# A change to a kernel

A Trainium2 kernel in raw Bass. Each change is traced through the code before it is run; then its result is given, and at the end why.

## The inputs

From the reference program:

~~~python
D_MODEL = 1024
BATCH = 1
SEQ = 256
DEPTH = 1
CHUNK = 64
N_META = 16
HEAD_DIM = 64
Q_BLOCK = 128
POOL_WINDOWS = (2, 4, 8, 16)
N_POOL_GROUPS = 4
POOL_WIDTH = D_MODEL // 4
POOL_GROUP = POOL_WIDTH // N_POOL_GROUPS
FOX_HEADS = (3 * D_MODEL // 8) // HEAD_DIM
FOX_WIDTH = FOX_HEADS * HEAD_DIM
SB_HEADS = (3 * D_MODEL // 8) // HEAD_DIM
SB_WIDTH = SB_HEADS * HEAD_DIM
MIX_WIDTH = POOL_WIDTH + FOX_WIDTH + SB_WIDTH
IN_WIDTH = POOL_WIDTH + 3 * FOX_WIDTH + FOX_HEADS + 3 * SB_WIDTH
IN_SPLITS = (
    POOL_WIDTH,
    POOL_WIDTH + FOX_WIDTH,
    POOL_WIDTH + 2 * FOX_WIDTH,
    POOL_WIDTH + 3 * FOX_WIDTH,
    POOL_WIDTH + 3 * FOX_WIDTH + FOX_HEADS,
    POOL_WIDTH + 3 * FOX_WIDTH + FOX_HEADS + SB_WIDTH,
    POOL_WIDTH + 3 * FOX_WIDTH + FOX_HEADS + 2 * SB_WIDTH,
)
D_FF = ((8 * D_MODEL // 3 + 255) // 256) * 256
EPS = 1e-6
D_MIX = D_MODEL
D_RWKV = D_MIX // 2
D_NSA = D_MIX - D_RWKV
RWKV_HEADS = D_RWKV // HEAD_DIM
NSA_KV_HEADS = 2
def setup_inputs(seed=0):
    out = dict(first_inputs(seed))
    for name, value in second_inputs(seed + 1).items():
        if name != "x":
            out[name + "_2"] = value
    return out
def setup_inputs(seed=0):
    import zlib
    import numpy as np
    out = dict(_drawn_inputs(seed))
    spreads = {}
    factors = {'norm1_g_2': 3.236,
     'rwkv_k_k_2': 46.632,
     'rwkv_k_a_2': 4.785,
     'rwkv_lnx_w_2': 55.032,
     'rwkv_lnx_b_2': 200.0,
     'nsa_pe_k_2': 92.756,
     'nsa_pe_v_2': 24.672,
     'norm2_g_2': 13.166,
     'norm_f_g_2': 22.39}
    for name, (base, spread) in spreads.items():
        noise = np.random.default_rng([zlib.crc32(name.encode()), seed]).standard_normal(out[name].shape)
        drawn = base * np.exp(spread * noise) if base else spread * noise
        out[name] = __import__('jax').numpy.asarray(drawn.astype(out[name].dtype))
    for name, factor in factors.items():
        out[name] = (out[name] * factor).astype(out[name].dtype)
    return out
~~~

## The kernel

This version passes the check below. Parts that the changes do not touch are left out, as marked.

~~~python
from contextlib import ExitStack
import numpy as np
import concourse.bass as bass
from concourse import mybir
P = 128
ALU = mybir.AluOpType
ACT = mybir.ActivationFunctionType
AX = mybir.AxisListType
F32 = mybir.dt.float32
F32R = mybir.dt.float32r
D = 1024
KT = D // P
SEQ = 256
META = 16
CTX = META + SEQ
HD = 64
# ... lines 17 to 21 left out
KS0, QS0, VS0, VF0, FL0, KF0, QF0, U0 = 0, 3, 6, 9, 12, 13, 16, 19
# ... lines 23 to 35 left out
NQH = GQA * KVH
# ... lines 37 to 46 left out
SLOTS = 4
# ... lines 48 to 57 left out
B_OUT2 = B_CMP + 4
B_UP2 = B_OUT2 + KT // 2
B_DOWN2 = B_UP2 + FT
T_IN1 = 0
T_OUT1 = T_IN1 + TILES1
T_UP1 = T_OUT1 + KT
T_DOWN1 = T_UP1 + 2 * FT
T_IN2 = T_DOWN1 + FT
T_OUT2 = T_IN2 + TILES2
T_UP2 = T_OUT2 + KT
T_DOWN2 = T_UP2 + 2 * FT
T_END = T_DOWN2 + FT
PHASES = ((T_IN1, B_IN1), (T_OUT1, B_OUT1), (T_UP1, B_UP1), (T_DOWN1, B_DOWN1), (T_IN2, B_IN2),
          (T_OUT2, B_OUT2), (T_UP2, B_UP2), (T_DOWN2, B_DOWN2), (T_END, None))
def phase_of(t):
    return next(n for n in range(len(PHASES) - 1) if t < PHASES[n + 1][0])
def place(t):
    t0, b0 = PHASES[phase_of(t)]
    return b0 + (t - t0) // 2, (t - t0) % 2
def freed(t):
    n = phase_of(t)
    k, layer = t - PHASES[n][0], n // 4
    if n % 4 == 0:
        return f"proj{layer + 1}_ready", k + 1
    if n % 4 == 1:
        return "out_ready", layer * KT + k + 1
    if n % 4 == 2:
        return ("gate_ready", "up_ready")[k % 2], layer * FT + k // 2 + 1
    return ("down_ready", (layer + 1) * KT) if k == FT - 1 else ("down_used", layer * (FT - 1) + k + 1)
NORMS = ("norm1", "norm_ff1", "norm3", "norm_ff2", "norm6")
# ... lines 88 to 94 stand in the diff
def shifted_upto(t):
    return sum(is_shifted(n) for n in range(t + 1))
def plain_upto(t):
    return t + 1 - shifted_upto(t)
def nth(name):
    return NORMS.index(name) + 1
def normed(name, k):
    return FEEDING.index(name) * KT + k + 1
def constant_tables():
    i = np.arange(P)
    c = {}
    c["ones"] = np.ones((P, P))
    c["eps"] = np.full((P, 1), EPS)
    c["one"] = np.ones((P, 1))
    c["ident"] = np.eye(P)
    c["neg_ones"] = -np.ones((P, P))
    c["neg_from"] = -(i[:, None] >= i[None, :]).astype(float)
    strict = i[:, None] < i[None, :]
    c["strict"] = strict.astype(float)
    c["strict_add"] = np.where(strict, 0.0, NEG)
    a = np.where(np.arange(META + P)[None, :] <= META + i[:, None], 0.0, NEG)
    b = np.where(np.arange(CTX)[None, :] <= META + P + i[:, None], 0.0, NEG)
    c["causal1"] = np.concatenate([a, b], 1)
    sel = np.zeros((P, HEADS1, P))
    for h in range(HEADS1):
        sel[h, h] = 1.0
    c["pick_head"] = sel.reshape(P, -1)
    c["head_ones"] = np.kron(np.eye(2), np.ones((HD, HD)))
    slopes = 2.0 ** (-8.0 * np.arange(1, NQH + 1) / NQH)
    k = np.arange(SEQ)
# ... lines 125 to 160 left out
VEC_WIDTHS = {
    "norm1": KT, "norm2": KT, "norm3": KT,
# ... lines 163 to 169 left out
def build_program(nc, xT, weights, consts, vecs, out):
    ctx = ExitStack()
    sems = {}
    def S(name):
        if name not in sems:
            sems[name] = ctx.enter_context(nc.semaphore(name))
        return sems[name]
# ... lines 177 to 180 left out
    with ctx:
# ... lines 182 to 184 left out
        res = sb("res", [P, KT, CTX])
        act_in = sb("act_in", [P, KT, CTX])
        yT = sb("yT", [P, KT, SEQ])
        flat = sb("scratch", [P, 5632])
        nrm = sb("nrm", [P, 2, CTX])
# ... lines 190 to 195 left out
        act_hi = parts("act_hi", [P, KT, CTX])
        act_lo = parts("act_lo", [P, KT, CTX])
# ... lines 198 to 202 left out
        ps = ctx.enter_context(nc.psum_tensor("ps", [P, 8, 512], F32))
        def C(name, parts=P):
            at, w = CONST_AT[name]
            return cst[0:parts, at:at + w]
        def V(name, j=0, n=1):
            at, _ = VEC_AT[name]
            return vec[:, at + j:at + j + n]
# ... lines 210 to 220 left out
        sq = act_in
# ... lines 222 to 229 left out
        heads_out = act_in[:, :, :].rearrange("p a b -> p (a b)")[:, 0:6 * SEQ].rearrange("p (t q) -> p t q", t=6)
# ... lines 231 to 235 left out
        proj, at = carve(0, TILES1, CTX)
# ... lines 237 to 263 left out
        act_flat = act_in[:, :, :].rearrange("p a b -> p (a b)")
# ... lines 265 to 305 left out
        def _(sp):
            half = KT * CTX // 2
            flat_res = res[:].rearrange("p k t -> p (k t)")
            sp.dma_start(flat_res[:, 0:half], xT[:, 0:half]).then_inc(S("x_landed_a"), 16)
            sp.dma_start(flat_res[:, half:2 * half], xT[:, half:2 * half]).then_inc(S("x_landed_b"), 16)
# ... lines 311 to 342 left out
        def _(pool):
            step = Steps(pool, "pool_steps")
            pool.wait_ge(S("norm_squares"), KT)
            pool.dma_start(cst[:, CONST_FIRST:CONST_W], consts[:, CONST_FIRST:CONST_W]).then_inc(S("tables_landed"), 16)
            pool.dma_start(vec[:, VEC_FIRST:VEC_W], vecs[:, VEC_FIRST:VEC_W]).then_inc(S("tables_landed"), 16)
            pool.wait_ge(S("normed"), normed("norm4", KT - 1))
# ... lines 349 to 353 left out
            signal(pool, pool.tensor_tensor(f0, lsum, f0, ALU.subtract), "decay_exclusive")
# ... lines 355 to 370 left out
            signal(pool, pool.tensor_tensor(r_raw, r_raw,
                                            V("r_k", 0, PAIRS).unsqueeze(2).to_broadcast([P, PAIRS, SEQ]), ALU.mult),
# ... lines 373 to 386 left out
            for level in range(2, LEVELS):
# ... lines 388 to 390 left out
                if level == 2:
                    pool.wait_ge(S("bonus_gated"), 1)
                    signal(pool, pool.tensor_tensor(gate_w, gate_w,
                                                    V("lnx_w", 0, PAIRS).unsqueeze(2).to_broadcast([P, PAIRS, SEQ]),
# ... lines 395 to 413 left out
        def _(pe):
# ... lines 415 to 418 left out
            def tile_products(dst, slot, n, first=None, order=range(KT)):
                for at, k in enumerate(order):
                    if first is not None:
                        pe.wait_ge(S("normed"), normed(first, at))
                    mm = part_products(dst, slot, k, act_hi[:, k, 0:n], act_lo[:, k, 0:n], at == 0, at == KT - 1)
# ... lines 424 to 426 left out
            def sum_squares(name, tokens):
                for k in range(KT):
                    pe.wait_ge(S("norm_squares"), (nth(name) - 1) * KT + k + 1)
                    mm = pe.matmul(ps[:, norm_bank(name), 0:tokens], C("ones"), sq[:, k, 0:tokens],
                                   start=(k == 0), stop=(k == KT - 1))
                mm.then_inc(S("norm_sums"), 1)
# ... lines 433 to 473 left out
            sum_squares("norm1", CTX)
            def half_of(h):
                return slice(HD * (h % 2), HD * (h % 2) + HD)
            def sb_logits(r):
                for j in range(2):
                    hs = half_of(j)
                    q = proj[hs, QS0 + r, META:CTX]
                    k = proj[hs, KS0 + r, :]
# ... lines 482 to 503 left out
            def fox_scores(r):
                for j in range(2):
                    h = 2 * r + j
                    hs = half_of(j)
                    q = proj[hs, QF0 + r, META:CTX]
                    k = proj[hs, KF0 + r, :]
# ... lines 510 to 537 left out
            for t in range(TILES1):
                if t == VF0 + 4:
                    pe.wait_ge(S("tables_landed"), 32)
                    pe.wait_ge(S("proj1_copied_a"), (VF0 + 3) // 2)
                    pe.wait_ge(S("proj1_copied_b"), (VF0 + 3) // 2)
                    for kt, (t0, nt) in enumerate(((META, P), (META + P, P), (0, META))):
                        for f in range(6):
                            mm = pe.transpose(ps[0:nt, 2 * kt + f // 4, (f % 4) * P:(f % 4 + 1) * P],
                                              proj[:, VS0 + f, t0:t0 + nt], C("ident"))
# ... lines 547 to 550 left out
                if t == TILES1 - 1:
                    pe.wait_ge(S("proj1_copied_a"), (U0 + 1) // 2)
                    pe.wait_ge(S("proj1_copied_b"), U0 // 2)
                    pe.wait_ge(S("decay_sums"), 1)
                    fox_scores(0)
                pe.wait_ge(S("w_split"), T_IN1 + t + 1)
                if t >= 2:
                    pe.wait_ge(S("proj1_copied_" + "ab"[t % 2]), (t - 2) // 2 + 1)
                tile_products(ps[:, 6 + t % 2, 0:CTX], (T_IN1 + t) % SLOTS, CTX,
                              "norm1" if t == 0 else None).then_inc(S("proj1_ready"), 1)
            pe.wait_ge(S("proj1_copied_a"), (TILES1 + 1) // 2)
            pe.wait_ge(S("proj1_copied_b"), TILES1 // 2)
# ... lines 563 to 577 left out
            for t in range(2):
                mm = pe.matmul(ps[:, 4 + t, 0:SEQ], V("pool_w", t * P, P), pool_s[:, 0, t, META:CTX],
# ... lines 580 to 600 left out
            sum_squares("norm_ff1", SEQ)
            feed_forward(1, T_UP1)
            for k in range(KT):
                pe.wait_ge(S("norm_squares"), (nth("norm3") - 1) * KT + k + 1)
                kw = dict(stop=(k == KT - 1), skip_group_check=True)
                pe.matmul(ps[:, 3, 0:SEQ], C("ones"), sq[:, k, 0:SEQ], start=(k == 0), **kw)
                mm = pe.matmul(ps[:, 3, SEQ:2 * SEQ], C("ones"), sq_gained[:, k, :], start=False, **kw)
            mm.then_inc(S("norm_sums"), 1)
# ... lines 609 to 626 left out
            def decay_and_rate():
                pe.wait_ge(S("lora_inputs"), 1)
                for f in range(PAIRS):
                    cs = slice((f % 2) * SEQ, (f % 2 + 1) * SEQ)
                    pe.matmul(ps[:, 2 + f // 2, cs], V("w2a2", f * P, P)[0:HD], lora_w, start=True, stop=True)
                    mm = pe.matmul(ps[:, 4 + f // 2, cs], V("w2a2", f * P, P)[HD:P], proj2[HD:P, WA0, :],
                                   start=True, stop=True)
                mm.then_inc(S("lora_products"), 1)
            def gates():
                pe.wait_ge(S("lora_inputs"), 2)
                for f in range(PAIRS):
                    mm = pe.matmul(ps[:, 6 + f // 2, (f % 2) * SEQ:(f % 2 + 1) * SEQ], V("g2", f * P, P), sdg,
# ... lines 639 to 841 left out
            def cmp_compressed():
                pe.wait_ge(S("cmp_vector"), 2)
                for q in range(2):
                    for g in range(KVH):
                        pe.matmul(ps[grp(g), 2, 0:CMP_PAD], V("cmp_w2k", q * HD, HD),
                                  hid_f[:, q, g * CMP_PAD:(g + 1) * CMP_PAD], start=(q == 0), stop=(q == 1),
                                  skip_group_check=True)
                for g in range(KVH):
                    for q in range(2):
                        mm = pe.matmul(ps[0:CMP_PAD, 2, P + g * HD:P + (g + 1) * HD],
                                       hid_f[:, 2 + q, g * CMP_PAD:(g + 1) * CMP_PAD],
                                       V("cmp_w2v", q * HD, HD), start=(q == 0), stop=(q == 1), skip_group_check=True)
# ... lines 854 to 912 left out
            sum_squares("norm_ff2", SEQ)
# ... lines 914 to 916 left out
        def _(act):
            step = Steps(act, "scalar_steps")
            act.preload_act_table_set("natural_log_exp_and_others")
            def norm_root(name, src_ready, n, src, tokens, ahead=()):
                for k in range(KT):
                    act.wait_ge(S(src_ready[k // 4] if name == "norm1" else src_ready), n if name == "norm1" else n - KT + k + 1)
                    act.activation(sq[:, k, 0:tokens], src[:, k, :], ACT.Square).then_inc(S("norm_squares"), 1)
                for t in ahead:
                    split_hi(t)
                act.wait_ge(S("norm_squares"), nth(name) * KT)
                act.wait_ge(S("norm_sums"), nth(name))
                step(act.activation(nrm[:, 0, 0:tokens], ps[:, norm_bank(name), 0:tokens], ACT.Ln,
                                    bias=C("eps"), scale=1.0 / D))
                signal(act, act.activation(nrm[:, 1, 0:tokens], nrm[:, 0, 0:tokens], ACT.Exp, scale=-0.5),
                       "norm_root", nth(name))
            def split_hi(t, i=None, per_step=0):
                b, half = place(t)
                step = 0 if i is None else i
                if half == 0 or t in (T_IN1,):
                    act.wait_ge(landed[b % RING], step * (16 * per_step // (2 * RING)) + 16 * (b // RING + 1))
                if t >= SLOTS:
                    name, n = freed(t - SLOTS)
                    act.wait_ge(S(name), n if i is None else i * (per_step // (2 if name in ("gate_ready", "up_ready")
                                                                              else 1)) + n)
                act.activation(w_hi[:, t % SLOTS].rearrange("p k c -> p (k c)"),
                               ring[:, b % RING, half].rearrange("p k c -> p (k c)"), ACT.Copy)\
                    .then_inc(S("w_rounded"), 1)
            def round_tiles(n, tokens, src, tiles=range(KT)):
                for k in tiles:
                    if n is not None:
# ... lines 947 to 956 stand in the diff
                step(act.activation(sb_nlm, ps[0:META, 2:4, 0:SEQ], ACT.Abs))
                act.activation(sb_nl, sb_nl, ACT.Exp, scale=-1.0)
                step(act.activation(sb_nlm, sb_nlm, ACT.Exp, scale=-1.0))
# ... lines 960 to 970 stand in the diff
                    step(act.activation(fl_t[0:6, 1, :], fl_t[0:6, 0, :], ACT.Abs))
                    step(act.activation(fl_t[0:6, 1, :], fl_t[0:6, 1, :], ACT.Exp, scale=-1.0))
                    signal(act, act.activation(fl_t[0:6, 1, :], fl_t[0:6, 1, :], ACT.Ln, bias=C("one", 6)),
                           "forget_log")
                if t == VF0 + 7:
                    sb_logarithms(0)
            act.wait_ge(S("tables_landed"), 32)
            def fox_exps(r):
                act.wait_ge(S("fox_max"), r + 1)
                for j in range(2):
                    for t, (c0, nk) in enumerate(((0, META + P), (META + P, CTX))):
                        ins = act.activation(s_row[:, j, c0:c0 + nk], s_row[:, j, c0:c0 + nk], ACT.Exp,
                                             bias=mx[:, t, j:j + 1], accum_out=den[:, t, j:j + 1])
                signal(act, ins, "fox_exps", r + 1)
            for r in range(3):
                fox_exps(r)
                act.wait_ge(S("sb_sums"), r + 1)
                if r > 0:
                    act.wait_ge(S("sb_out"), r)
                act.activation(sb_pT, ps[:, 0:2, 0:384], ACT.Exp)
                signal(act, act.activation(sb_pTm, ps[0:META, 2:4, 0:SEQ], ACT.Exp), "sb_weights", r + 1)
                act.wait_ge(S("fox_turned"), r + 1)
                if r > 0:
                    act.wait_ge(S("fox_out"), r)
                act.activation(fox_pT, ps[:, 4:6, 0:384], ACT.Copy)
                signal(act, act.activation(fox_pTm, ps[0:META, 6, :].rearrange("p (h q) -> p h q", h=2), ACT.Copy),
                       "fox_weights", r + 1)
                if r < 2:
                    sb_logarithms(r + 1)
            for n, (t0, t1) in enumerate(((0, 5), (5, 6))):
# ... lines 1001 to 1005 left out
                signal(act, act.activation(hsq[:, t0:t1, :], heads_out[:, t0:t1, :], ACT.Square), "head_squares",
                       n + 1)
            round_tiles_after = (("pool_y", 1, 0, 2), ("heads_y", 1, 2, 7), ("heads_y", 2, 7, 8))
            for n, (t0, t1) in enumerate(((0, 5), (5, 6))):
# ... lines 1010 to 1012 left out
                step(act.activation(dst, src, ACT.Ln, bias=C("eps"), scale=1.0 / HD))
                signal(act, act.activation(dst, dst, ACT.Exp, scale=-0.5), "head_root", n + 1)
            def feed_forward(layer, t_up):
                def one(j, i=None):
# ... lines 1017 to 1020 left out
                    split_hi(t_up + 2 * j + SLOTS, i, 2 * UNROLL)
                    act.wait_ge(S("gate_kept"), step + (at + 1))
                    act.activation(sig[:, m, :], sig[:, m, :], ACT.Exp, scale=-1.0).then_inc(own, 1)
                    act.wait_ge(own, step * 2 + (2 * at + 1))
                    act.activation(sig[:, m, :], sig[:, m, :], ACT.Ln, bias=C("one")).then_inc(own, 1)
                    act.wait_ge(own, step * 2 + (2 * at + 2))
                    act.activation(sig[:, m, :], sig[:, m, :], ACT.Exp, scale=-1.0).then_inc(S("sigmoid"), 1)
                    split_hi(t_up + 2 * j + 1 + SLOTS, i, 2 * UNROLL)
                    act.wait_ge(S("hid_full"), step + (at + 1))
                    if i is None:
                        dst = hid_hi[:, j, :]
                    else:
                        dst = hid_hi[:, bass.ds(i * UNROLL + j, 1), :].rearrange("p o t -> p (o t)")
                    act.activation(dst, sig2[:, m, :], ACT.Copy).then_inc(S("hid_rounded"), 1)
                one(0)
                one(1)
                with act.Fori(0, (FT - 2) // UNROLL) as i:
                    for u in range(UNROLL):
                        one(2 + u, i)
                t_down = t_up + 2 * FT
                ahead = down_ahead(layer)
                split_hi(t_down + SLOTS)
                with act.Fori(0, (ahead - 1) // UNROLL) as i:
                    for u in range(UNROLL):
                        split_hi(t_down + SLOTS + 1 + u, i, UNROLL)
                for d in range(1 + (ahead - 1) // UNROLL * UNROLL, ahead):
                    split_hi(t_down + SLOTS + d)
            for name, n, k0, k1 in round_tiles_after:
                act.wait_ge(S(name), n)
                round_tiles(None, SEQ, yT, MIXER_ORDER[1][k0:k1])
# ... lines 1051 to 1057 stand in the diff
                act.activation(sq[:, k, 0:SEQ], res[:, k, META:CTX], ACT.Square)
                act.activation(sq_gained[:, k, :], res[:, k, META:CTX], ACT.Square, scale=V("norm3", k))\
                    .then_inc(S("norm_squares"), 1)
            split_hi(T_IN2 + SLOTS - 1)
            act.wait_ge(S("norm_squares"), nth("norm3") * KT)
            act.wait_ge(S("norm_sums"), nth("norm3"))
            step(act.activation(nrm[:, 0, 0:SEQ], ps[:, 3, 0:SEQ], ACT.Ln, bias=C("eps"), scale=1.0 / D))
            act.activation(nrm[:, 1, 0:SEQ], nrm[:, 0, 0:SEQ], ACT.Exp, scale=-0.5)
            signal(act, act.activation(nrm[:, 0, 0:SEQ], nrm[:, 0, 0:SEQ], ACT.Exp, scale=-1.0), "norm_root",
                   nth("norm3"))
# ... lines 1068 to 1074 stand in the diff
                act.wait_ge(S("proj2_plain"), plain_upto((KC0, VC0)[x]))
                for g in range(KVH):
                    for q in range(2):
                        full = proj2[HD * g:HD * (g + 1), (KC0, VC0)[x], q:q + 255]
                        view = bass.AP(full.tensor, full.offset, [full.ap[0], [2, CMP_PAIRS], [CMP_STRIDE, N_CMP]])
                        act.activation(blk[HD * q:HD * (q + 1), x, :, g * CMP_PAD:g * CMP_PAD + N_CMP], view, ACT.Copy)
                act.activation(blk[:, x, :, N_CMP], V(("pe_k", "pe_v")[x], 0, CMP_PAIRS), ACT.Copy)\
                    .then_inc(S("blk_gathered"), 1)
            def keep(n, bank, dst):
                act.wait_ge(S("tokens_turned"), n)
                act.activation(dst.rearrange(flat3), ps[:, bank:bank + 2, :].rearrange("p a b -> p (a b)"), ACT.Copy)\
                    .then_inc(S("tokens_kept"), 1)
            one = "p j t -> p (j t)"
            for t in range(TILES2):
                act.wait_ge(S("proj2_ready"), t + 1)
                if is_shifted(t):
                    k = shifted_upto(t) - 1
                    if k >= 2:
                        act.wait_ge(S("shifted"), k - 1)
                    act.activation(shift_buf[:, k % 2, 1:1 + SEQ], ps[:, t % 2, 0:SEQ], ACT.Copy, scale=V("mu", t))\
                        .then_inc(S("shift_scaled"), 1)
                elif t == GL0:
                    act.activation(proj2[0:24, t, :], ps[0:24, t % 2, 0:SEQ], ACT.Sigmoid).then_inc(S("proj2_plain"), 1)
                else:
                    if t >= 21:
                        act.activation(hsb[:, t - 21, :], ps[:, t % 2, SEQ:2 * SEQ], ACT.Copy)
                    act.activation(proj2[:, t, :], ps[:, t % 2, 0:SEQ], ACT.Copy,
                                   scale=HD ** -0.5 if Q0 <= t < Q0 + 4 else 1.0).then_inc(S("proj2_plain"), 1)
                if t + SLOTS < TILES2:
                    split_hi(T_IN2 + t + SLOTS)
# ... lines 1105 to 1111 left out
                if t in (1, 2):
                    for f in range(PAIRS):
                        ins = act.activation((f0, f2)[t - 1][:, f, :],
                                             ps[:, 2 * t + f // 2, (f % 2) * SEQ:(f % 2 + 1) * SEQ], ACT.Sigmoid,
                                             bias=V(("w0", "a0")[t - 1], f))
                    signal(act, ins, "lora_sigmoids", t)
                if t == 3:
                    act.wait_ge(S("lora_products"), 2)
                    signal(act, act.activation(gate_w.rearrange(one), ps[:, 6:8, :].rearrange("p a b -> p (a b)"),
                                               ACT.Copy), "gates_kept", 1)
                if K0 <= t < K0 + 4:
                    j = t - K0
                    act.wait_ge(S("shifted"), shifted_upto(t))
                    act.activation(scr[:, j, :], proj2[:, t, :], ACT.Square, scale=V("k_k", j))\
                        .then_inc(S("key_squares"), 1)
                if t == 4:
                    act.wait_ge(S("lora_products"), 3)
                    signal(act, act.activation(branch.rearrange("p t n -> p (t n)"), ps[:, 2, 0:48], ACT.Copy),
                           "gates_kept", 2)
                    act.preload_act_table_set("natural_log_exp_and_others")
                if t == 5:
                    act.wait_ge(S("one_minus"), 1)
                    for j in range(PAIRS):
                        ins = act.activation(knew[:, j, :], f2[:, j, :], ACT.Identity, scale=V("k_a", j),
                                             bias=om_ka[:, j:j + 1])
                    signal(act, ins, "key_factor")
                if t == 6:
                    act.wait_ge(S("decay_scanned"), 1)
                    act.activation(p_inv, lsum, ACT.Exp, scale=DECAY).then_inc(S("decay_powers"), 1)
                    act.activation(p_inc, lsum, ACT.Exp, scale=-DECAY).then_inc(S("decay_powers"), 1)
                    act.wait_ge(S("decay_exclusive"), 1)
                    act.activation(p_exc, f0, ACT.Exp, scale=-DECAY).then_inc(S("decay_powers"), 1)
                if t == 7:
                    act.wait_ge(S("key_sums_kept"), 1)
                    step(act.activation(scr, scr, ACT.Ln))
                    signal(act, act.activation(scr, scr, ACT.Exp, scale=-0.5), "key_root")
# ... lines 1148 to 1153 left out
                if t >= 15 and t % 2:
# ... lines 1155 to 1158 left out
                    act.activation(pb.rearrange(flat3), ps[:, 2:4, :].rearrange("p a b -> p (a b)"), ACT.Copy)\
# ... lines 1160 to 1171 left out
            def nsa_exps(u):
                act.wait_ge(S("nsa_max"), u + 1)
                for g in range(KVH):
                    for t, (c0, n) in enumerate(((0, P), (P, SEQ))):
                        row = s_nsa[:, u % 2, g, c0:c0 + n]
                        ins = act.activation(row, row, ACT.Exp, scale=-1.0, bias=mx_n[:, u % 2, t, g:g + 1],
# ... lines 1178 to 1180 left out
            signal(act, act.activation(vt_nsa.rearrange("p b t c -> p (b t c)"), ps[:, 3, :], ACT.Copy), "nsa_values")
            act.wait_ge(S("cmp_vector"), 1)
            step(act.activation(gel, gel, ACT.Exp, scale=-GELU))
            step(act.activation(gel, gel, ACT.Ln, bias=C("one")))
            signal(act, act.activation(gel, gel, ACT.Exp, scale=-1.0), "cmp_scalar", 1)
            nsa_exps(0)
            act.wait_ge(S("inverse_used"), 2)
            signal(act, act.activation(w1t.rearrange(flat3), ps[:, 6:8, :].rearrange("p a b -> p (a b)")[:, 0:768],
                                       ACT.Copy), "w1_kept")
            act.wait_ge(S("cmp_products"), 2)
            act.activation(kcmp, ps[:, 2, 0:CMP_PAD], ACT.Copy)
            signal(act, act.activation(vcmp, ps[0:CMP_PAD, 2, P:2 * P], ACT.Copy), "cmp_scalar", 2)
            def output_root(cp):
# ... lines 1194 to 1196 left out
                step(act.activation(y_rs, ps[:, 2, :], ACT.Ln, bias=C("gn_eps"), scale=1.0 / HD))
                signal(act, act.activation(y_rs, y_rs, ACT.Exp, scale=-0.5), "y_root", cp + 1)
            def output_squares(cp):
                act.wait_ge(S("y_ready"), cp + 1)
                act.activation(ysq, ps[:, 7, :], ACT.Square).then_inc(S("y_squares"), 1)
            for u in range(UNITS):
# ... lines 1203 to 1205 left out
                if u > 1:
                    act.wait_ge(S("nsa_out"), u - 1)
                act.activation(pt_nsa[:, u % 2], ps[:, 4:6, 0:P + SEQ], ACT.Copy).then_inc(S("nsa_weights"), 1)
                if u == 0:
                    act.wait_ge(S("cmp_vector"), 3)
                    act.activation(s_cmp, s_cmp, ACT.Exp).then_inc(S("cmp_scalar"), 1)
                if u == 2:
                    act.wait_ge(S("cmp_products"), 4)
                    act.activation(pt_cmp.rearrange("p t q -> p (t q)"), ps[:, 2, SEQ:2 * SEQ], ACT.Copy)\
                        .then_inc(S("cmp_scalar"), 1)
                if u == 3:
                    output_squares(0)
                if u in (4, 5, 6):
                    split_hi(T_OUT2 + u - 4)
                if u == 5:
                    output_root(0)
                    output_squares(1)
                if u == 6:
                    act.wait_ge(S("nsa_out_copied"), GQA + 1)
                    round_tiles(None, SEQ, yT, MIXER_ORDER[2][0:1])
                if u == 7:
                    output_root(1)
                    act.wait_ge(S("nsa_out_copied"), GQA + 2)
                    round_tiles(None, SEQ, yT, MIXER_ORDER[2][1:2])
            split_hi(T_OUT2 + 3)
            for a in (2, 3):
                act.wait_ge(S("nsa_out_copied"), GQA + 1 + a)
                round_tiles(None, SEQ, yT, MIXER_ORDER[2][a:a + 1])
            act.wait_ge(S("rwkv_finished"), 2)
            round_tiles(None, SEQ, yT, MIXER_ORDER[2][4:8])
# ... lines 1236 to 1242 stand in the diff
        def _(dve):
            step = Steps(dve, "vector_steps")
            def split_lo(t, i=None, per_step=0):
                b, half = place(t)
                dve.wait_ge(S("w_rounded"), t + 1 if i is None else i * per_step + (t + 1))
                dve.tensor_tensor(w_lo[:, t % SLOTS].rearrange("p k c -> p (k c)"),
                                  ring[:, b % RING, half].rearrange("p k c -> p (k c)"),
                                  w_hi[:, t % SLOTS].rearrange("p k c -> p (k c)").bitcast(F32), ALU.subtract)\
                    .then_inc(S("w_split"), 1)
            def rest(name, k, tokens, src, at=None):
                dve.wait_ge(S("act_rounded"), normed(name, k if at is None else at))
                dve.tensor_tensor(act_lo[:, k, 0:tokens], src[:, k, 0:tokens], act_hi[:, k, 0:tokens].bitcast(F32),
                                  ALU.subtract).then_inc(S("normed"), 1)
            def normalise(name, gain, t0, tokens):
                dve.wait_ge(S("norm_root"), nth(name))
                for k in range(KT + 1):
                    if k < KT:
                        dve.scalar_tensor_tensor(act_in[:, k, 0:tokens], res[:, k, t0:t0 + tokens],
                                                 V(gain, k), nrm[:, 1, 0:tokens], ALU.mult, ALU.mult)\
                            .then_inc(S("act_full"), 1)
# ... lines 1263 to 1272 stand in the diff
                dve.wait_ge(S("sb_softplus"), r + 1)
                step(dve.scalar_tensor_tensor(sb_nl, ps[:, 0:2, 0:384], 0.0, sb_nl, ALU.max, ALU.add))
                dve.tensor_tensor(sb_nl[:, :, 0:P], sb_nl[:, :, 0:P], strict, ALU.mult)
                dve.tensor_tensor(sb_nl[:, :, SEQ:SEQ + P], sb_nl[:, :, SEQ:SEQ + P], strict, ALU.mult)
                signal(dve, dve.scalar_tensor_tensor(sb_nlm, ps[0:META, 2:4, 0:SEQ], 0.0, sb_nlm, ALU.max, ALU.add),
                       "sb_logs", r + 1)
            causal = C("causal1").unsqueeze(1).to_broadcast([P, 2, META + P + CTX])
            def fox_maxima(r):
                dve.wait_ge(S("fox_scores"), r + 1)
                step(dve.tensor_tensor(s_row, ps[:, 4:6, 0:META + P + CTX], causal, ALU.add))
                dve.tensor_reduce(mx[:, 0, :], s_row[:, :, 0:META + P], AX.X, ALU.max, negate=True)
# ... lines 1284 to 1294 stand in the diff
                    for kt, nt in enumerate((P, P, META)):
                        dve.wait_ge(S("v1_turned"), kt + 1)
                        src = ps[0:nt, 2 * kt:2 * kt + 2, :].rearrange("p a b -> p (a b)")[:, 0:12 * HD]
                        dve.tensor_copy(vtok[0:nt, kt].rearrange("p h d -> p (h d)"), src)\
                            .then_inc(S("v1_copied"), 1)
                if t == VF0 + 5:
                    dve.wait_ge(S("proj1_copied_a"), FL0 // 2 + 1)
                    signal(dve, dve.tensor_scalar(fl_t[0:6, 0, :], proj[0:6, FL0, :], V("forget_bias")[0:6], None,
                                                  ALU.add), "forget_logit")
                if t == VF0 + 7:
                    dve.wait_ge(S("forget_log"), 1)
                    step(dve.scalar_tensor_tensor(fl_t[0:6, 0, :], fl_t[0:6, 0, :], 0.0, fl_t[0:6, 1, :],
                                                  ALU.min, ALU.subtract))
                    step(dve.memset(fl_t[0:6, 1, :], 1.0))
                    signal(dve, dve.tensor_tensor_scan(negc[0:6, :], fl_t[0:6, 1, :], fl_t[0:6, 0, :], 0.0,
                                                       ALU.mult, ALU.subtract), "decay_sums")
                if t == VF0 + 8:
                    sb_negated_logs(0)
            fox_maxima(0)
            def pool_windows():
                dve.wait_ge(S("proj1_copied_a"), 11)
                dve.wait_ge(S("proj1_copied_b"), 10)
                u = proj[:, U0:U0 + 2, :]
                lo, hi = slice(0, HD), slice(HD, P)
                a, b = pool_s[:, 0], pool_s[:, 1]
                step(dve.tensor_tensor(a[:, :, 1:CTX], u[:, :, 1:CTX], u[:, :, 0:CTX - 1], ALU.add))
                step(dve.tensor_tensor(b[:, :, 3:CTX], a[:, :, 3:CTX], a[:, :, 1:CTX - 2], ALU.add))
                step(dve.scalar_tensor_tensor(a[lo, 0, META:CTX], a[lo, 0, META:CTX], 1 / 2, u[lo, 0, META:CTX],
                                              ALU.mult, ALU.subtract))
                step(dve.scalar_tensor_tensor(a[hi, 0, META:CTX], b[hi, 0, META:CTX], 1 / 4, u[hi, 0, META:CTX],
                                              ALU.mult, ALU.subtract))
                step(dve.tensor_tensor(a[:, 1, 7:CTX], b[:, 1, 7:CTX], b[:, 1, 3:CTX - 4], ALU.add))
                step(dve.tensor_tensor(b[:, 1, 15:CTX], a[:, 1, 15:CTX], a[:, 1, 7:CTX - 8], ALU.add))
                step(dve.scalar_tensor_tensor(a[lo, 1, META:CTX], a[lo, 1, META:CTX], 1 / 8, u[lo, 1, META:CTX],
                                              ALU.mult, ALU.subtract))
                signal(dve, dve.scalar_tensor_tensor(a[hi, 1, META:CTX], b[hi, 1, META:CTX], 1 / 16,
                                                     u[hi, 1, META:CTX], ALU.mult, ALU.subtract), "pool_diff")
# ... lines 1332 to 1351 left out
            for t in range(2):
                ins = dve.tensor_scalar(yT[:, t, :], ps[:, 4 + t, 0:SEQ], V("pool_scale", t), None, ALU.mult)
            signal(dve, ins, "pool_y")
            for n, (t0, t1) in enumerate(((0, 5), (5, 6))):
                dve.wait_ge(S("head_root"), n + 1)
                for t in range(t0, t1):
                    gain, y = (V("sb_gain", t), 5 + t) if t < 3 else (V("fox_gain", t - 3), t - 1)
# ... lines 1359 to 1361 left out
            def mixer_output(layer, t_out):
# ... lines 1363 to 1365 left out
                for t in range(KT):
                    dve.wait_ge(S("out_ready"), (layer - 1) * KT + t + 1)
                    dve.tensor_tensor(res[:, t, META:CTX], ps[:, t % 4, 0:SEQ], res[:, t, META:CTX], ALU.add)\
                        .then_inc(S("out_added"), 1)
                    if t < KT - 1:
                        split_lo(t_out + t + SLOTS)
            def feed_forward(layer, t_up):
                def one(j, i=None):
# ... lines 1374 to 1379 left out
                    split_lo(t_up + 2 * j + SLOTS, i, 2 * UNROLL)
# ... lines 1381 to 1389 left out
                    split_lo(t_up + 2 * j + 1 + SLOTS, i, 2 * UNROLL)
# ... lines 1391 to 1396 left out
                    dve.tensor_tensor(lo, sig2[:, m, :], hi.bitcast(F32), ALU.subtract).then_inc(S("hid_ready"), 1)
# ... lines 1398 to 1404 left out
                split_lo(t_down + SLOTS)
                with dve.Fori(0, (ahead - 1) // UNROLL) as i:
                    for u in range(UNROLL):
                        split_lo(t_down + SLOTS + 1 + u, i, UNROLL)
                for d in range(1 + (ahead - 1) // UNROLL * UNROLL, ahead):
                    split_lo(t_down + SLOTS + d)
            def add_down(layer):
                for t in range(KT):
                    dve.wait_ge(S("down_ready"), (layer - 1) * KT + t // 2 * 2 + 2)
                    dve.tensor_tensor(res[:, t, META:CTX], ps[:, 4 + t // 2, (t % 2) * SEQ:(t % 2 + 1) * SEQ],
                                      res[:, t, META:CTX], ALU.add).then_inc(S("down_added"), 1)
            mixer_output(1, T_OUT1)
            split_lo(T_UP1 + SLOTS - 1)
            normalise("norm_ff1", "norm2", META, SEQ)
            feed_forward(1, T_UP1)
            add_down(1)
            split_lo(T_IN2 + SLOTS - 1)
            step(dve.tensor_tensor(gain34[:], V("norm3", 0, KT), V("norm4", 0, KT), ALU.mult))
            dve.wait_ge(S("norm_root"), nth("norm3"))
            signal(dve, dve.tensor_tensor(nrm[:, 0, 0:SEQ], ps[:, 3, SEQ:2 * SEQ], nrm[:, 0, 0:SEQ], ALU.mult),
                   "norm4_mean")
            dve.wait_ge(S("norm4_root"), 1)
            step(dve.tensor_tensor(nrm[:, 0, 0:SEQ], nrm[:, 0, 0:SEQ], nrm[:, 1, 0:SEQ], ALU.mult))
            for k in range(KT + 1):
                if k < KT:
                    dve.scalar_tensor_tensor(act_in[:, k, 0:SEQ], res[:, k, META:CTX], gain34[:, k:k + 1],
                                             nrm[:, 0, 0:SEQ], ALU.mult, ALU.mult).then_inc(S("act_full"), 1)
                if k > 0:
                    rest("norm4", k - 1, SEQ, act_in)
            for k in range(KT):
                dve.scalar_tensor_tensor(res[:, k, META:CTX], res[:, k, META:CTX], V("norm3", k), nrm[:, 1, 0:SEQ],
                                         ALU.mult, ALU.mult).then_inc(S("norm3_ready"), 1)
            dve.wait_ge(S("normed"), normed("norm4", KT - 1))
            dve.memset(shift_buf[:, :, 0:1], 0.0)
            dve.tensor_scalar(om_ka, V("k_a", 0, PAIRS), -1.0, 1.0, ALU.mult, ALU.add).then_inc(S("one_minus"), 1)
            dve.tensor_scalar(neg_kk, V("k_k", 0, PAIRS), -1.0, None, ALU.mult)
            step(dve.tensor_scalar(om_mu, V("mu", 0, MIXED), -1.0, 1.0, ALU.mult, ALU.add))
# ... lines 1442 to 1467 left out
            for t in range(TILES2):
# ... lines 1469 to 1473 left out
                if t + SLOTS < TILES2:
                    split_lo(T_IN2 + t + SLOTS)
# ... lines 1476 to 1514 left out
                if t == 17:
                    for j in range(PAIRS):
                        ins = dve.scalar_tensor_tensor(gate_b[:, j, :], gate_b[:, j, :], V("lnx_b", j), gate_w[:, j, :],
# ... lines 1518 to 1580 left out
            def cmp_centred():
                dve.wait_ge(S("cmp_products"), 3)
                dve.tensor_copy(vown_src, ps[:, 2, SEQ:SEQ + P]).then_inc(S("cmp_values"), 1)
                bias = C("cmp_bias").rearrange("p (t h n) -> p t h n", t=2, h=NQH)
                for g in range(KVH):
                    ins = dve.tensor_tensor(s_cmp[:, :, g * GQA:(g + 1) * GQA, :],
                                            ps[:, (2, 7)[g], 0:P].rearrange("p (t h n) -> p t h n", t=2, h=GQA),
                                            bias[:, :, g * GQA:(g + 1) * GQA, :], ALU.add)
                step(ins)
                step(dve.tensor_reduce(flat_m, flat_s, AX.X, ALU.max))
                dve.tensor_tensor(flat_s, flat_s, flat_m.unsqueeze(2).to_broadcast(wide), ALU.subtract)\
# ... lines 1592 to 1623 left out
            for u in range(UNITS):
# ... lines 1625 to 1643 left out
                if u in (4, 5, 6):
                    split_lo(T_OUT2 + u - 4)
# ... lines 1646 to 1650 left out
            split_lo(T_OUT2 + 3)
# ... lines 1652 to 1655 left out
            split_lo(T_UP2 + SLOTS - 1)
            normalise("norm_ff2", "norm5", META, SEQ)
            feed_forward(2, T_UP2)
            add_down(2)
            dve.wait_ge(S("norm_root"), nth("norm6"))
            for k in range(KT):
                dve.scalar_tensor_tensor(yT[:, k, :], res[:, k, META:CTX], V("norm6", k), nrm[:, 1, 0:SEQ],
# ... lines 1663 to 1674 left out
    both = np.stack([g, u], 1).reshape(-1, P, TILE)
# ... lines 1676 to 1678 left out
def layout(i):
# ... lines 1680 to 1683 left out
    fl = np.concatenate([fl, np.zeros((D, P - fl.shape[1]), fl.dtype)], 1)
# ... lines 1685 to 1689 left out
    vecs = {
        "norm1": cols(i["norm1"][0]), "norm2": cols(i["norm2"][0]), "norm3": cols(i["final_norm"]),
# ... lines 1692 to 1705 left out
    gl = np.concatenate([gl, np.zeros((D, P - gl.shape[1]), gl.dtype)], 1)
    q = q.reshape(D, KVH, GQA, HD).transpose(0, 2, 1, 3).reshape(D, -1)
# ... lines 1708 to 1713 left out
    wn = wo[512:].reshape(KVH, GQA, HD, D).transpose(1, 0, 2, 3).reshape(512, D)
# ... lines 1715 to 1731 left out
def kernel(**inputs):
# ... lines 1733 to 1743 left out
    return got.reshape(P, KT, SEQ).transpose(2, 1, 0).reshape(1, SEQ, D)
~~~

## The check

Each version is built for the chip and then run in the instruction-level simulator with its race detector on. The run must end, and the outputs must be finite and agree with the reference within bounds. A version can fail by a data race, a semaphore race, a deadlock, NaN or inf, wrong values, a read of memory that it has not written, or a refusal by the build. The simulator fills memory that was never written with NaN and refuses most reads of bytes that still belong to an earlier tile.

## Change 1, to the kernel above

~~~diff
--- before.py
+++ after.py
@@ -88,7 +88,7 @@
 FEEDING = ("norm1", "mixer1", "norm_ff1", "norm4", "mixer2", "norm_ff2")
 MIXER_ORDER = {1: (0, 1, 5, 6, 7, 2, 3, 4), 2: (4, 5, 6, 7, 0, 1, 2, 3)}
 def norm_bank(name):
-    return 7 if name in ("norm1", "norm_ff1", "norm_ff2") else 3
+    return {"norm1": 5, "norm_ff1": 7, "norm_ff2": 7}.get(name, 3)
 UNITS = 2 * GQA
 def is_shifted(t):
     return t < MIXED and t != GL0
@@ -947,10 +947,17 @@
                         act.wait_ge(S("act_full"), n + k + 1)
                     act.activation(act_hi[:, k, 0:tokens], src[:, k, 0:tokens], ACT.Copy).then_inc(S("act_rounded"), 1)
             act.wait_ge(S("consts_landed"), 16)
-            norm_root("norm1", ("x_landed_a", "x_landed_b"), 16, res[:, :, 0:CTX], CTX, range(T_IN1, T_IN1 + SLOTS))
-            round_tiles(0, CTX, act_in)
-            def scale_of(t):
-                return HD ** -0.5 if QS0 <= t < QS0 + 3 or QF0 <= t < QF0 + 3 else 1.0
+            for k in range(KT):
+                act.wait_ge(S("x_landed_" + "ab"[k // 4]), 16)
+                act.activation(sq[:, k, 0:CTX], res[:, k, :], ACT.Square).then_inc(S("norm_squares"), 1)
+            split_hi(T_IN1)
+            split_hi(T_IN1 + 1)
+            act.wait_ge(S("norm_sums"), nth("norm1"))
+            step(act.activation(nrm[:, 0, 0:CTX], ps[:, norm_bank("norm1"), 0:CTX], ACT.Ln, bias=C("eps"),
+                                scale=1.0 / D))
+            act.activation(nrm[:, 1, 0:CTX], nrm[:, 0, 0:CTX], ACT.Exp, scale=-0.5).then_inc(S("norm_root"), 1)
+            split_hi(T_IN1 + 2)
+            split_hi(T_IN1 + 3)
             def sb_logarithms(r):
                 act.wait_ge(S("sb_logits"), r + 1)
                 act.activation(sb_nl, ps[:, 0:2, 0:384], ACT.Abs)
@@ -960,11 +967,6 @@
                 act.activation(sb_nl, sb_nl, ACT.Ln, bias=C("one"))
                 signal(act, act.activation(sb_nlm, sb_nlm, ACT.Ln, bias=C("one", META)), "sb_softplus", r + 1)
             for t in range(TILES1):
-                if t % 2 == 0:
-                    n = 6 if t == FL0 else P
-                    act.wait_ge(S("proj1_ready"), t + 1)
-                    act.activation(proj[0:n, t, :], ps[0:n, 6 + t % 2, 0:CTX], ACT.Copy, scale=scale_of(t))\
-                        .then_inc(S("proj1_copied_a"), 1)
                 split_hi(T_IN1 + t + SLOTS)
                 if t == VF0 + 6:
                     act.wait_ge(S("forget_logit"), 1)
@@ -1051,7 +1053,7 @@
             for t in range(KT - 1):
                 split_hi(T_OUT1 + t + SLOTS)
             norm_root("norm_ff1", "out_added", KT, res[:, :, META:CTX], SEQ, (T_UP1 + SLOTS - 1,))
-            round_tiles(KT, SEQ, act_in)
+            round_tiles(0, SEQ, act_in)
             feed_forward(1, T_UP1)
             for k in range(KT):
                 act.wait_ge(S("down_added"), k + 1)
@@ -1068,7 +1070,7 @@
             act.wait_ge(S("norm4_mean"), 1)
             step(act.activation(nrm[:, 0, 0:SEQ], nrm[:, 0, 0:SEQ], ACT.Ln, bias=C("eps"), scale=1.0 / D))
             signal(act, act.activation(nrm[:, 0, 0:SEQ], nrm[:, 0, 0:SEQ], ACT.Exp, scale=-0.5), "norm4_root")
-            round_tiles(2 * KT, SEQ, act_in)
+            round_tiles(KT, SEQ, act_in)
             act.preload_act_table_set("sigmoid_and_others")
             flat3 = "p n v -> p (n v)"
             def gather_blocks(x):
@@ -1236,7 +1238,7 @@
             for t in range(KT - 1):
                 split_hi(T_OUT2 + t + SLOTS)
             norm_root("norm_ff2", "out_added", 2 * KT, res[:, :, META:CTX], SEQ, (T_UP2 + SLOTS - 1,))
-            round_tiles(3 * KT, SEQ, act_in)
+            round_tiles(2 * KT, SEQ, act_in)
             feed_forward(2, T_UP2)
             norm_root("norm6", "down_added", 2 * KT, res[:, :, META:CTX], SEQ)
         @block.vector
@@ -1263,10 +1265,18 @@
                     if k > 0:
                         rest(name, k - 1, tokens, act_in)
             dve.wait_ge(S("vecs_landed"), 16)
-            for t in range(3):
+            for k in range(KT):
+                if k == KT - 2:
+                    split_lo(T_IN1)
+                dve.wait_ge(S("x_landed_" + "ab"[k // 4]), 16)
+                dve.tensor_scalar(act_hi[:, k, 0:CTX], res[:, k, :], V("norm1", k), None, ALU.mult)\
+                    .then_inc(S("act_rounded"), 1)
+                dve.wait_ge(S("act_rounded"), normed("norm1", k))
+                dve.scalar_tensor_tensor(act_lo[:, k, 0:CTX], res[:, k, :], V("norm1", k),
+                                         act_hi[:, k, 0:CTX].bitcast(F32), ALU.mult, ALU.subtract)\
+                    .then_inc(S("normed"), 1)
+            for t in range(1, SLOTS):
                 split_lo(T_IN1 + t)
-            normalise("norm1", "norm1", 0, CTX)
-            split_lo(T_IN1 + 3)
             strict = C("strict").unsqueeze(1).to_broadcast([P, 2, P])
             def sb_negated_logs(r):
                 dve.wait_ge(S("tables_landed"), 32)
@@ -1284,11 +1294,13 @@
                 signal(dve, dve.tensor_reduce(mx[:, 1, :], s_row[:, :, META + P:META + P + CTX], AX.X, ALU.max,
                                               negate=True), "fox_max", r + 1)
             for t in range(TILES1):
-                if t % 2:
-                    dve.wait_ge(S("proj1_ready"), t + 1)
-                    scale = HD ** -0.5 if QS0 <= t < QS0 + 3 or QF0 <= t < QF0 + 3 else 1.0
-                    dve.tensor_scalar(proj[:, t, :], ps[:, 6 + t % 2, 0:CTX], scale, None, ALU.mult)\
-                        .then_inc(S("proj1_copied_b"), 1)
+                dve.wait_ge(S("proj1_ready"), t + 1)
+                if t == 0:
+                    dve.wait_ge(S("norm_root"), nth("norm1"))
+                n = 6 if t == FL0 else P
+                scale = HD ** -0.5 if QS0 <= t < QS0 + 3 or QF0 <= t < QF0 + 3 else 1.0
+                dve.scalar_tensor_tensor(proj[0:n, t, :], ps[0:n, 6 + t % 2, 0:CTX], scale, nrm[0:n, 1, 0:CTX],
+                                         ALU.mult, ALU.mult).then_inc(S("proj1_copied_" + "ab"[t % 2]), 1)
                 split_lo(T_IN1 + t + SLOTS)
                 if t == VF0 + 4:
                     dve.wait_ge(S("tables_landed"), 32)
~~~

### Trace

1. The diff, in order.
- `norm_bank`: norm1 moves from PSUM bank 7 to 5; norm_ff1 and norm_ff2 stay at 7, the rest at 3.
- Scalar prologue: `norm_root("norm1")` is inlined, the four `split_hi` are spread around it, and `round_tiles(0, CTX, act_in)` and `scale_of` go. Touches `sq`, `nrm`, `norm_squares`, `norm_sums`, `norm_root`.
- Scalar tile loop: the even copies into `proj` (`proj1_copied_a`) go.
- `round_tiles` bases 8, 16, 24 become 0, 8, 16 (`act_full`).
- Vector prologue: `act_hi`/`act_lo` are made from `res * norm1`; `split_lo` is reordered; `normalise("norm1")` goes.
- Vector tile loop: all 21 copies of banks 6/7, multiplied by `nrm[0:n, 1, 0:CTX]`.

2. Algebra. The old projection was W^T(x·g·r) with r per token. The new one is (W^T(x·g))·r·scale. Tokens lie on the free axis of `ps[..., 0:CTX]` and of `nrm[:, 1, 0:CTX]`. The `ones` matmul puts the same sum on all 128 partitions, so `nrm[0:n]` holds the right r for any output row. `forget_bias` is added after the copy, so no bias is scaled. Every tile, U0 and FL0 included, came from the same normalised input. The split keeps its form: hi rounded, lo = x·g − hi. Values agree.

3. Bank 5. Was the move needed? PE issues `sum_squares("norm1", CTX)`, then tile 0 into bank 6 and tile 1 into bank 7 without waiting for `norm_root`. The scalar Ln may read the sums during those tiles. The Trainium skill's PSUM page makes two engines on one bank and quadrant an error, so bank 7 would collide with tile 1. Bank 5 does not. Next printed writer of bank 5: the V transposes at t = VF0+4 = 13, with kt=2 and f=4,5. They wait `proj1_copied_a` >= 6, and those increments follow `dve.wait_ge(S("norm_root"), nth("norm1"))` at t=0, which follows the Ln. Ordered.

4. Scalar prologue. Squares for k=0..7 wait `x_landed_a` (k<4) or `x_landed_b`; `norm_squares` reaches 8. PE needs k+1 for each, then raises `norm_sums` to 1. The dropped wait on `norm_squares` >= 8 is implied by `norm_sums` >= 1. `step(...)` orders Ln before Exp, as in `norm_root`. Exp raises `norm_root` to 1 = nth("norm1"). `consts_landed` still precedes `C("eps")`. Pool's wait for 8 squares is still met.

5. Vector prologue, k=0: wait `x_landed_a`, write `act_hi[:, 0]`, `act_rounded`=1, wait >= normed("norm1",0)=1, write `act_lo`, `normed`=1. k=4 waits `x_landed_b`. k=6 first runs `split_lo(0)`, waiting `w_rounded` >= 1. k=7 ends at 8 for both semaphores. `V("norm1")` is covered by `vecs_landed`. Is the self-wait necessary? The vector-engine page says the DRAIN after every DVE op does not make a same-engine read-after-write safe; the wait supplies that order. Operands: SBUF tensors, one [P,1] scalar, float32r outputs, all starting at partition 0. `act_lo` was already written by the vector engine, so its writes to these parts are not new in kind.

6. Can two engines' increments of `act_rounded` meet one wait? Vector makes 1..8. Scalar's next increments are mixer1's, after `S("pool_y")`, which vector signals long after waiting for 8. They cannot overlap. `normed` stays with vector and reaches 8, so mixer1 begins at normed("mixer1",0)=9 as before.

7. `act_full`: norm1's 8 increments are gone. norm_ff1 now produces 1..8 and waits 0+k+1; norm4 produces 9..16 and waits 8+k+1; norm_ff2 produces 17..24 and waits 16+k+1. Mixer rounds pass `None`. Counts match; the printed lines have no other waiter.

8. Start-up deadlock? Scalar: squares, `split_hi(0)`, `split_hi(1)`, wait `norm_sums`, roots, `split_hi(2)`, `split_hi(3)`. PE's sums depend only on squares and constants. Vector's `split_lo(0)` needs the first of these; `split_lo(1..3)` need `w_rounded` 2..4. PE tile 0 needs `w_split` >= 1 and `normed`. Vector reaches tile 0 after `split_lo(3)`, which scalar reaches without vector's tile loop. No cycle. `w_split` still counts tiles in order 0,1,2,3.

9. Tile loop, first trips. t=0: wait `proj1_ready` 1 and `norm_root` 1, copy bank 6, `a`=1, `split_lo(4)` waits `w_rounded` 5. Scalar's `split_hi(4)` waits freed(0) = `proj1_ready` 1. t=1: bank 7, `b`=1. PE tile 2 waits `a` >= 1, tile 3 waits `b` >= 1. t=12 (FL0): n=6, `a`=7, meeting FL0//2+1=7 at t=14. t=20: `a`=11, `b`=10; `pool_windows` asks 11 and 10. The `w_lo` slot reuse is ordered through `w_rounded`, raised after scalar saw `proj1_ready`.

10. Does vector taking even tiles make a cycle in the middle? Scalar t=15 waits `forget_logit`, given by vector at t=14 after `split_lo(18)`; scalar did `split_hi(18)` at t=14. Vector t=16 needs `w_rounded` 21, given by scalar's `split_hi(20)` at t=16 before `sb_logarithms(0)`; `forget_log` came at t=15. Then `decay_sums` is raised. Vector t=17 blocks in `sb_negated_logs(0)` until `sb_softplus`, which needs `sb_logits`. The PE call is in omitted lines. Previously scalar's copy of tile 18 sat behind `sb_logarithms(0)`, and PE tile 20 needs `a` >= 10, that copy; so in the passing code the logits had to come before tile 20. Up to tile 19 PE needs copies through 17 and `w_split` 20, all issued before vector blocks. Tile 20 then waits `decay_sums`, `a` 10 and `b` 9, all reachable. No cycle.

11. Copy operands: `ps` is the only PSUM input, `nrm` comes from SBUF, the scalar is immediate, and output is float32 SBUF. The one-PSUM-input rule holds. Both semaphores now come from one engine.

12. Reuse of memory. `act_in` is now only `sq` in this phase; its last reader is PE, done at `norm_sums`, which scalar waits on directly and vector through `norm_root`. Later scratch views of `act_in` therefore follow it. `nrm` is next rewritten by scalar in norm_ff1 after `out_added`, issued by vector after all 21 reads. The last proj copies precede bank 6/7 reuse: PE waits `a` >= 11 and `b` >= 10 after the loop. Lines 433 to 473 are left out and are not judged.

13. Weighing. No fault follows from the printed lines. The riskiest new access is the scalar read of the norm1 sums while PE runs tiles 0 and 1; `"norm1": 5` separates the banks, and the `norm_root` wait at t=0 orders the later transposes. The second is the even-tile hand-over around t=17, closed in step 10. The forecast is a pass, with residual risk in the omitted PE lines.

Verdict before the run: it passes the check (chance of passing: 88 in 100).

### Result

The version passed the check. It also gave the right result on a Trainium2 chip.

## Why change 1 passed

A near version failed with a data race:

~~~text
PsumBankConflict: PSUM bank conflict (core 0): PE WRITE(ps) and the earlier Activation READ(ps) both use PSUM bank 7, partitions 0-31, and nothing orders them: the earlier instruction is Activation instruction #11 and engine PE is only synchronized with Activation instructions through #10.
Prior Instruction I-4730 : ACT Activation wait:S[norm_sums]>=1 out=[dt.float32@nrm_set:[[544, 128], [1, 272]]] in=[dt.float32@ps_set+3584:[[4096, 128], [1, 272]], dt.float32@cst_set+128:[[5765, 128], [1, 1]], 0.0009765625, 0] func=ActivationFunctionType.Ln  update:S[scalar_steps]++1
[cut]
~~~

From that version to this one:

~~~diff
--- before.py
+++ after.py
@@ -89,5 +89,5 @@
 MIXER_ORDER = {1: (0, 1, 5, 6, 7, 2, 3, 4), 2: (4, 5, 6, 7, 0, 1, 2, 3)}
 def norm_bank(name):
-    return 7 if name in ("norm1", "norm_ff1", "norm_ff2") else 3
+    return {"norm1": 5, "norm_ff1": 7, "norm_ff2": 7}.get(name, 3)
 UNITS = 2 * GQA
 def is_shifted(t):
~~~

The place most likely to break is the bank that holds the norm1 sums. Before the change, tile 0 needed `normed`, which the vector engine raised only after `norm_root`, so the scalar Ln had finished reading bank 7 before any projection wrote banks 6 and 7. The change builds `act_hi`/`act_lo` from `res` and the gain alone, so PE may run tiles 0 and 1 while the Ln still reads the sums; `if t >= 2` gives those two tiles no copy wait.

`{"norm1": 5, "norm_ff1": 7, "norm_ff2": 7}` puts the sums where neither tile writes. Bank 5's next printed PE writer, the V transposes at t = 13, waits for copies that follow `dve.wait_ge(S("norm_root"), nth("norm1"))`.

The near version differs only in that line. Its message names the Activation Ln waiting `norm_sums` >= 1, reading `ps_set+3584`, which is 7 × 512, against a PE write in bank 7. The PE instruction's id is cut off; it is likely tile 1's first product. The rule comes from the message and from the Trainium skill's PSUM page: two engines on one bank and quadrant need an order. This version's chip run gave the right result; the near version's chip behaviour is not run.

The trace in hindsight. The forecast was right. Step 3 decided it: it found that PE no longer waits for the root, and named bank 7 with tile 1, the conflict in the near version's message. The recounts hold: waits of 6 at t = 13, 7 `a` copies by t = 12, 11 and 10 at the end, and `act_full` ranges 1..8, 9..16, 17..24. One detail of step 10 is off: at t = 17 vector stops first in `split_lo(21)`, before `sb_negated_logs(0)`, because its `w_rounded` 22 comes from scalar's `split_hi(21)`, which follows `sb_logarithms(0)`. Both stops wait for the same logits, and the copy of tile 17 and `w_split` 20 come before either, so the conclusion stands. Step 10 also inferred when PE issues the first logits, since that call is left out, and step 12 set the left-out PE lines aside; the pass settles both for the simulator. The chip run gave the right result as well.

To carry over. When a change lets matmuls start before a normalisation root is computed, check which PSUM bank the root is still read from and whether the first matmuls, which have no copy wait, write that bank.
